# Rounding and splitting of the three weight-column sums in the seven-product MLP groups, with the semaphores between DVE, ACT and PE

A Trainium2 kernel in raw Bass, reviewed for correctness before it was run.

## The reference

~~~python
import math
import jax, jax.numpy as jnp
from jax import lax
import numpy as np
D_MODEL = 2048
BATCH = 1
SEQ = 256
DEPTH = 1
CHUNK = 64
Q_BLOCK = 128
MLA_HEADS = 8
MLA_Q_LORA = 512
MLA_KV_LORA = 256
MLA_NOPE = 128
MLA_ROPE = 64
MLA_V = 128
ROPE_THETA = 10000.0
FOX_HEADS = 8
FOX_HEAD_DIM = 128
D_FF = 4 * D_MODEL
EPS = 1e-6
OFF_CQ = 0
OFF_CKV = OFF_CQ + MLA_Q_LORA
OFF_KR = OFF_CKV + MLA_KV_LORA
OFF_FQ = OFF_KR + MLA_ROPE
OFF_FK = OFF_FQ + FOX_HEADS * FOX_HEAD_DIM
OFF_FV = OFF_FK + FOX_HEADS * FOX_HEAD_DIM
OFF_FF = OFF_FV + FOX_HEADS * FOX_HEAD_DIM
OFF_G = OFF_FF + FOX_HEADS
D_IN = OFF_G + 2 * D_MODEL
kernel_name = "hybrid_mla_fox_gated_block"
def rmsnorm(x, g):
    xf = x.astype(jnp.float32)
    y = xf * lax.rsqrt(jnp.mean(xf * xf, axis=-1, keepdims=True) + EPS)
    return (y * g.astype(jnp.float32)).astype(x.dtype)
def rope_tables(seq_len):
    pos = jnp.arange(seq_len, dtype=jnp.float32)
    inv = 1.0 / (ROPE_THETA ** (jnp.arange(0, MLA_ROPE, 2, dtype=jnp.float32) / MLA_ROPE))
    ang = pos[:, None] * inv[None, :]
    return jnp.cos(ang), jnp.sin(ang)
def apply_rope(x, cos, sin):
    half = x.shape[-1] // 2
    x1, x2 = x[..., :half], x[..., half:]
    c = cos.astype(x.dtype)
    s = sin.astype(x.dtype)
    return jnp.concatenate([x1 * c - x2 * s, x1 * s + x2 * c], axis=-1)
def block_attention(q, k, v, scale, chunk_causal, cum=None):
    B, H, S, Dq = q.shape
    Dv = v.shape[-1]
    nb = S // Q_BLOCK
    qb = q.reshape(B, H, nb, Q_BLOCK, Dq).transpose(2, 0, 1, 3, 4)
    k_pos = jnp.arange(S)
    xs = (jnp.arange(nb), qb)
    if cum is not None:
        cb = cum.reshape(B, H, nb, Q_BLOCK).transpose(2, 0, 1, 3)
        xs = xs + (cb,)
    def one_block(args):
        i, q_blk = args[0], args[1]
        s = jnp.einsum('bhqd,bhkd->bhqk', q_blk, k,
                       preferred_element_type=jnp.float32) * scale
        q_pos = i * Q_BLOCK + jnp.arange(Q_BLOCK)
        if chunk_causal:
            mask = (k_pos // CHUNK)[None, :] <= (q_pos // CHUNK)[:, None]
        else:
            mask = k_pos[None, :] <= q_pos[:, None]
        if cum is not None:
            c_blk = args[2]
            s = s + c_blk[..., :, None] - cum[:, :, None, :]
        s = jnp.where(mask, s, -jnp.inf)
        p = jax.nn.softmax(s, axis=-1)
        return jnp.einsum('bhqk,bhkd->bhqd', p.astype(v.dtype), v)
    out = lax.map(one_block, xs)
    return out.transpose(1, 2, 0, 3, 4).reshape(B, H, S, Dv)
def mla_branch(proj, q_norm, w_uq, kv_norm, w_ukv, cos, sin):
    B, S, _ = proj.shape
    cq = rmsnorm(proj[..., OFF_CQ:OFF_CKV], q_norm)
    q = (cq @ w_uq).reshape(B, S, MLA_HEADS, MLA_NOPE + MLA_ROPE).transpose(0, 2, 1, 3)
    ckv = rmsnorm(proj[..., OFF_CKV:OFF_KR], kv_norm)
    kv = (ckv @ w_ukv).reshape(B, S, MLA_HEADS, MLA_NOPE + MLA_V).transpose(0, 2, 1, 3)
    k_nope, v = kv[..., :MLA_NOPE], kv[..., MLA_NOPE:]
    k_rope = apply_rope(proj[:, None, :, OFF_KR:OFF_FQ], cos, sin)
    q = jnp.concatenate([q[..., :MLA_NOPE], apply_rope(q[..., MLA_NOPE:], cos, sin)], axis=-1)
    k = jnp.concatenate(
        [k_nope, jnp.broadcast_to(k_rope, (B, MLA_HEADS, S, MLA_ROPE))], axis=-1)
    o = block_attention(q, k, v, 1.0 / math.sqrt(MLA_NOPE + MLA_ROPE), chunk_causal=True)
    return o.transpose(0, 2, 1, 3).reshape(B, S, MLA_HEADS * MLA_V)
def fox_branch(proj, f_bias):
    B, S, _ = proj.shape
    def heads(a):
        return a.reshape(B, S, FOX_HEADS, FOX_HEAD_DIM).transpose(0, 2, 1, 3)
    q = heads(proj[..., OFF_FQ:OFF_FK])
    k = heads(proj[..., OFF_FK:OFF_FV])
    v = heads(proj[..., OFF_FV:OFF_FF])
    logf = jax.nn.log_sigmoid((proj[..., OFF_FF:OFF_G] + f_bias).astype(jnp.float32))
    cum = jnp.cumsum(logf, axis=1).transpose(0, 2, 1)
    o = block_attention(q, k, v, 1.0 / math.sqrt(FOX_HEAD_DIM), chunk_causal=False, cum=cum)
    return o.transpose(0, 2, 1, 3).reshape(B, S, FOX_HEADS * FOX_HEAD_DIM)
def setup_inputs(seed: int = 0) -> dict:
    key = jax.random.key(seed)
    ks = jax.random.split(key, 20)
    f32 = jnp.float32
    def w(k, shape, fan_in):
        return jax.random.normal(k, shape, f32) * (fan_in ** -0.5)
    def gain(k, shape):
        return 1.0 + 0.02 * jax.random.normal(k, shape, f32)
    return {
        "x": jax.random.normal(ks[0], (BATCH, SEQ, D_MODEL), f32),
        "attn_norm": gain(ks[1], (DEPTH, D_MODEL)),
        "w_in": w(ks[2], (DEPTH, D_MODEL, D_IN), D_MODEL),
        "fox_f_bias": jax.random.uniform(ks[3], (DEPTH, FOX_HEADS), f32, 1.0, 6.0),
        "q_norm": gain(ks[4], (DEPTH, MLA_Q_LORA)),
        "w_uq": w(ks[5], (DEPTH, MLA_Q_LORA, MLA_HEADS * (MLA_NOPE + MLA_ROPE)), MLA_Q_LORA),
        "kv_norm": gain(ks[6], (DEPTH, MLA_KV_LORA)),
        "w_ukv": w(ks[7], (DEPTH, MLA_KV_LORA, MLA_HEADS * (MLA_NOPE + MLA_V)), MLA_KV_LORA),
        "w_mla_branch": w(ks[8], (DEPTH, MLA_HEADS * MLA_V, D_MODEL), MLA_HEADS * MLA_V),
        "w_fox_branch": w(ks[9], (DEPTH, FOX_HEADS * FOX_HEAD_DIM, D_MODEL), FOX_HEADS * FOX_HEAD_DIM),
        "w_out": w(ks[10], (DEPTH, D_MODEL, D_MODEL), D_MODEL),
        "mlp_norm": gain(ks[11], (DEPTH, D_MODEL)),
        "w_up": w(ks[12], (DEPTH, D_MODEL, D_FF), D_MODEL),
        "w_down": w(ks[13], (DEPTH, D_FF, D_MODEL), D_FF),
        "final_norm": gain(ks[14], (D_MODEL,)),
    }
def reference(x, attn_norm, w_in, fox_f_bias, q_norm, w_uq, kv_norm, w_ukv,
              w_mla_branch, w_fox_branch, w_out, mlp_norm, w_up, w_down, final_norm):
    S = x.shape[1]
    cos, sin = rope_tables(S)
    h = x
    for l in range(DEPTH):
        xn = rmsnorm(h, attn_norm[l])
        proj = xn @ w_in[l]
        y_mla = mla_branch(proj, q_norm[l], w_uq[l], kv_norm[l], w_ukv[l], cos, sin) @ w_mla_branch[l]
        y_fox = fox_branch(proj, fox_f_bias[l]) @ w_fox_branch[l]
        gates = jax.nn.sigmoid(proj[..., OFF_G:])
        g_mla, g_fox = gates[..., :D_MODEL], gates[..., D_MODEL:]
        h = h + (g_mla * y_mla + g_fox * y_fox) @ w_out[l]
        hn = rmsnorm(h, mlp_norm[l])
        u = jnp.square(jax.nn.relu(hn @ w_up[l]))
        h = h + u @ w_down[l]
    return rmsnorm(h, final_norm)
_drawn_inputs = setup_inputs
def setup_inputs(seed=0):
    import zlib
    import numpy as np
    out = dict(_drawn_inputs(seed))
    spreads = {}
    factors = {'attn_norm': 8.0, 'q_norm': 8.0, 'kv_norm': 8.0, 'mlp_norm': 9.471, 'final_norm': 7.739}
    for name, (base, spread) in spreads.items():
        noise = np.random.default_rng([zlib.crc32(name.encode()), seed]).standard_normal(out[name].shape)
        drawn = base * np.exp(spread * noise) if base else spread * noise
        out[name] = __import__('jax').numpy.asarray(drawn.astype(out[name].dtype))
    for name, factor in factors.items():
        out[name] = (out[name] * factor).astype(out[name].dtype)
    return out
~~~

## The kernel before

This version passed the check below.

Parts that the change does not touch are left out, as marked.

~~~python
import math
from contextlib import ExitStack
import numpy as np
import concourse.bass as bass
from concourse import mybir
F32 = mybir.dt.float32
F32R = mybir.dt.float32r
ALU = mybir.AluOpType
ACT = mybir.ActivationFunctionType
AX = mybir.AxisListType
P = 128
D = 2048
T = 256
TB = T // P
CHUNK = 64
HEADS = 8
DH = 128
ROPE = 64
Q_LORA, KV_LORA = 512, 256
D_FF = 4 * D
ROPE_THETA = 10000.0
EPS = 1e-6
KT = D // P
KQ, KKV = Q_LORA // P, KV_LORA // P
OFF_CKV = Q_LORA
OFF_KR = OFF_CKV + KV_LORA
OFF_FQ = OFF_KR + ROPE
OFF_FK = OFF_FQ + HEADS * DH
OFF_FV = OFF_FK + HEADS * DH
OFF_FF = OFF_FV + HEADS * DH
OFF_G = OFF_FF + HEADS
UNIT = 1024
SLABS, WIDE = 2, 512
KEY_SLABS, KEYS = 3, KV_LORA + ROPE + HEADS
RING = 4
WARM_UPS = 5
HALVED, LOADED_HALVED = 5, 2
AHEAD = 6
MLP_PARTS = 2
FF_PART = D_FF // MLP_PARTS
FF_CHUNKS = FF_PART // WIDE
FF_DOUBLES = FF_CHUNKS // 2
CHUNKS = D // WIDE
K_FF = FF_PART // P
FOX_SCALE = 1.0 / math.sqrt(DH)
MLA_SCALE = 1.0 / math.sqrt(DH + ROPE)
MASKED = -3.0e38
KEY_TILES = 3
FF = ROPE
# ... lines 50 to 56 left out
SEVEN = (4, 10)
SUMS = {k: n for n, k in enumerate(SEVEN)}
IN_CHUNK = {k // 4: n for n, k in enumerate(SEVEN)}
# ... lines 60 to 110 left out
GROUPS, N_UNITS = make_groups()
BY = {(gr.name, gr.g): gr for gr in GROUPS}
# ... lines 113 to 128 left out
TURNED = [("cq", 0), ("keys", 0), ("fq", 0), ("fq", 1), ("fk", 0), ("fk", 1),
# ... lines 130 to 132 left out
TURN_NO = {key: n for n, key in enumerate(TURNED)}
SPLIT_NO = {key: n for n, key in enumerate(key for key in TURNED if key[0][:2] in ("cq", "ke", "y_", "w_", "up"))}
TURN_UNITS = {"y": 6, "w": 8}
SCORES_IN = {("gates", 0): 1, ("gates", 1): 2, ("gates", 2): 3,
# ... lines 137 to 190 left out
DUE = make_due()
C_IDENT = 0
C_MASK_FOX = C_IDENT + P
C_MASK_MLA = C_MASK_FOX + 3 * P
C_COS = C_MASK_MLA + 3 * P
C_SIN = C_COS + TB * ROPE
C_ONE = C_SIN + TB * ROPE
C_EPS = C_ONE + 1
C_COUNT = C_EPS + 1
G_Q = 0
G_KV = G_Q + KQ
G_MLP = G_KV + KKV
G_FBIAS = G_MLP + KT
G_COUNT = G_FBIAS + 1
# ... lines 205 to 224 left out
def program(nc, stream, x_t, x_n, consts, gains, final_gain, cum_rows, prob_rows, turn_rows, out_n):
# ... lines 226 to 231 left out
    H = 48 * kib
# ... lines 233 to 249 left out
    A = o + 25 * kib
    x_hl = at("x_hl", A, KT, 2, T, dt=F32R)
    o_mla = at("o_mla", A, HEADS, 2, T, dt=F32R)
    B = A + 32 * kib
# ... lines 254 to 265 left out
    C = B + 32 * kib
# ... lines 267 to 279 left out
    E = C + 32 * kib
# ... lines 281 to 294 left out
    mean_last = at("mean_last", E + 14 * kib + 416, TB)
    turned_h = [turned_at(f"turned_h{i}", place) for i, place in enumerate((E + 9 * kib, C + 20 * kib, C + 24 * kib))]
    qr_hl = at("qr_hl", B + 24 * kib, HEADS // 2, 2, T, dt=F32R)
    prob_blocks = at("prob_blocks", E + 19 * kib, 2 * 3 * P)
    wsum = at("wsum", E + 8 * kib, 3, WIDE)
    wsum_lo = at("wsum_lo", E + 8 * kib, 3, WIDE, dt=F32R)
    wsum_hi = at("wsum_hi", E + 15 * kib, 3, WIDE, dt=F32R)
    assert sbuf0 + E + 22 * kib <= nc.sbuf_usable_end, (sbuf0 + E + 22 * kib, nc.sbuf_usable_end)
    ctx = ExitStack()
    with ctx:
        sem = lambda name: ctx.enter_context(nc.semaphore(name))
        bank = ctx.enter_context(nc.psum_tensor("bank", [P, 8, 512], F32))
# ... lines 307 to 317 left out
        X_PIECES = (slice(0, 2), slice(2, 4), slice(4, 8), slice(8, 12), slice(12, 16))
# ... lines 319 to 330 left out
        latents_squared = sem("latents_squared")
        keys_rotated = sem("keys_rotated")
        queries_rotated = sem("queries_rotated")
        key_rope_ready = sem("key_rope_ready")
        ff_exp = sem("ff_exp")
        ff_ln = sem("ff_ln")
        ff_abs = sem("ff_abs")
        cum_ready = sem("cum_ready")
        cum_stored = sem("cum_stored")
        cum_in = sem("cum_in")
        scored = sem("scored")
        max_ready = sem("max_ready")
        exp_done = sem("exp_done")
        normalized = sem("normalized")
        prob_turned = sem("prob_turned")
        prob_stored = sem("prob_stored")
        prob_in = sem("prob_in")
        mixed = sem("mixed")
        o_hi = sem("o_hi")
        o_split = sem("o_split")
        gate_done = sem("gate_done")
        merged = sem("merged")
        resid_done = sem("resid_done")
        resid_squared = sem("resid_squared")
        positive = sem("positive")
        hidden = sem("hidden")
        sums_done = sem("sums_done")
        sums_hi = sem("sums_hi")
        sums_split = sem("sums_split")
        wsum_pair = sem("wsum_pair")
        wsum_done = sem("wsum_done")
        wsum_rounded = sem("wsum_rounded")
        wsum_split = sem("wsum_split")
        seven_summed = sem("seven_summed")
        p1_copied = sem("p1_copied")
        products_summed = sem("products_summed")
        block_left = sem("block_left")
        totals_done = sem("totals_done")
        blocks_turned = sem("blocks_turned")
        blocks_stored = sem("blocks_stored")
        turned_in = sem("turned_in")
        queries_copied = sem("queries_copied")
        rotary_hi = sem("rotary_hi")
        rotary_split = sem("rotary_split")
        key_hi = sem("key_hi")
        turned_gained = sem("turned_gained")
        turned_hi = sem("turned_hi")
        turned_split = sem("turned_split")
        gained = sem("gained")
        block_summed = sem("block_summed")
        mean_begun = sem("mean_begun")
        half_summed = sem("half_summed")
        mean_added = sem("mean_added")
        final_left = sem("final_left")
        final_right = sem("final_right")
        stored = sem("stored")
        vec_step = sem("vec_step")
        pool_step = sem("pool_step")
        block = ctx.enter_context(nc.Block())
        X_NORM, Q_NORM, KV_NORM, MLP_NORM, LAST_NORM = range(5)
        SEVEN_AT = {gr.u0 + k: len(SEVEN) * gr.n + n for gr in GROUPS if gr.name[:2] == "up" for n, k in enumerate(SEVEN)}
        QUERIES = [key for key in TURNED if key[0] in ("fq", "uq_nope")]
        def query_tile(key):
            return turned_h[{("fq", 1): 1, ("uq_rope", 0): 2}.get(key, 0)][:]
        GAINED = {"cq": (0, G_Q), "keys": (1, G_KV), "w_out": (2, G_MLP)}
        def x_tile(k):
            return x_in[:, KT + T * k:KT + T * k + T]
        def x_columns(piece):
            return slice(KT + T * piece.start if piece.start else 0, KT + T * piece.stop)
        RIGHT_PIECES = [slice(2 * WIDE, 2 * WIDE + WIDE // 2), slice(2 * WIDE + WIDE // 2, 3 * WIDE),
                        slice(3 * WIDE, 4 * WIDE)]
        def slot_of(u):
            return u % RING
        def chunk(g):
            return slice(WIDE * g, WIDE * g + WIDE)
        def half_chunk(g, half):
            return slice(WIDE * g + half * WIDE // 2, WIDE * g + (half + 1) * WIDE // 2)
        def by_token(tile):
            return tile.rearrange("p a k b j -> p k b a j")
# ... lines 410 to 421 left out
        def _(sp):
            for n in range(RING):
                if n < LOADED_HALVED:
                    sp.dma_start(raw[:, n, 0:WIDE], stream[n, :, 0:WIDE]).then_inc(first_loaded[n], 16)
                    sp.dma_start(raw[:, n, WIDE:], stream[n, :, WIDE:]).then_inc(unit_loaded[n], 16)
                else:
                    sp.dma_start(raw[:, n], stream[n]).then_inc(unit_loaded[n], 16)
                c = x_columns(X_PIECES[n + 1])
                sp.dma_start(x_in[:, c], x_t[:, c]).then_inc(x_loaded[n + 1], 16)
            for u in range(RING, N_UNITS):
                sp.wait_ge(unit_split, u - RING + 1)
                sp.dma_start(raw[:, slot_of(u)], stream[u]).then_inc(unit_loaded[slot_of(u)], 16)
                if u == BY["down1", 0].u0 + RING:
                    sp.wait_ge(unit_used, BY["down1", 0].u0)
                    sp.dma_start(gain_rows[:], final_gain.partition_broadcast(P)).then_inc(gain_rows_in, 16)
            for tb in range(TB):
# ... lines 438 to 442 left out
        def _(pool):
# ... lines 444 to 461 left out
            steps = [0]
            def then_wait(ins):
                steps[0] += 1
                ins.then_inc(pool_step, 1)
                pool.wait_ge(pool_step, steps[0])
            def rotate(z, t, cos, sin):
                half = ROPE // 2
                then_wait(nc.gpsimd.tensor_tensor(t[:, :, 0:half], z[:, :, half:], sin[:, :, 0:half], ALU.mult))
                then_wait(nc.gpsimd.tensor_tensor(t[:, :, half:], z[:, :, 0:half], sin[:, :, half:], ALU.mult))
                then_wait(nc.gpsimd.tensor_tensor(z, z, cos, ALU.mult))
                return nc.gpsimd.tensor_tensor(z, z, t, ALU.add)
            cos, sin = (cst[:, c:c + TB * ROPE].rearrange("p (b r) -> p b r", b=TB) for c in (C_COS, C_SIN))
# ... lines 474 to 522 left out
        def _(pe):
# ... lines 524 to 579 left out
                nc.tensor.matmul(bank[:, to], rows(0), w(0), start=first, stop=False)
                nc.tensor.matmul(bank[:, to], rows(0), w(1), start=False, stop=False)
                return nc.tensor.matmul(bank[:, to], rows(1), w(0), start=False, stop=last)
            def double_group(gr, tile, before_unit):
                def rows(k, tb):
                    return lambda part: tile[:, k, part, tb * P:tb * P + P]
                def weights(k, c):
                    return lambda part: hl[:, slot_of(gr.unit[k]), part, c * WIDE:c * WIDE + WIDE]
                begun = set()
                def begin(to):
                    first = to not in begun
                    begun.add(to)
                    if first and to >= 4:
                        pe.wait_ge(products_summed, gr.n)
                    elif first:
                        had = (gr.before, gr.before_right)[to // 2]
                        if had.name[:2] == "up":
                            pe.wait_ge(totals_done, 4 * had.n + to + 1)
                        else:
                            pe.wait_ge(resid_done, RESID0[had.name] + had.g + 1)
                    return first
                def add_to(to, rows, w, last=False):
                    return three_passes(to, rows, w, begin(to), last)
                def seven_products(k):
                    n = SUMS[k]
                    last = n == len(SEVEN) - 1
                    sum_rows = lambda i: lambda part: sums_hl[:, n, i, part]
                    sum_weights = lambda i: lambda part: (wsum_lo if part else wsum_hi)[:, i]
                    if gr.n == 0:
                        pe.wait_ge(sums_split, n + 1)
                    pe.wait_ge(wsum_split, 2 * SEVEN_AT[gr.u0 + k] + 1)
                    add_to(7, sum_rows(2), sum_weights(1), last)
                    add_to(5, sum_rows(0), sum_weights(0), last)
                    pe.wait_ge(wsum_split, 2 * SEVEN_AT[gr.u0 + k] + 2)
                    add_to(6, sum_rows(1), sum_weights(2), last)
                    pe.wait_ge(unit_split, gr.unit[k] + 1)
                    add_to(4, rows(k, 0), weights(k, 0), last).then_inc(seven_summed, 1)
                    add_to(1, rows(k + 1, 1), weights(k, 1)).then_inc(unit_used, 1)
                    pe.wait_ge(unit_split, gr.unit[k + 1] + 1)
                    add_to(0, rows(k + 1, 0), weights(k + 1, 1))
                    add_to(2, sum_rows(3), weights(k + 1, 0)).then_inc(unit_used, 1)
                BANKS = [(0, 0), (1, 0), (0, 1), (1, 1)]
                k = 0
                if gr.before.name[:2] != "up":
                    for c in range(2):
                        for k in range(2):
                            before_unit(k)
                            pe.wait_ge(unit_split, gr.unit[k] + 1)
                            for tb in range(TB):
                                done = add_to(2 * c + tb, rows(k, tb), weights(k, c))
                            if c == 1:
                                done.then_inc(unit_used, 1)
                    k = 2
                while k < gr.units - 2:
                    before_unit(k)
                    if k in SUMS:
                        seven_products(k)
                        k += 2
                        continue
                    pe.wait_ge(unit_split, gr.unit[k] + 1)
                    for tb, c in BANKS:
                        done = add_to(2 * c + tb, rows(k, tb), weights(k, c))
                    done.then_inc(unit_used, 1)
                    k += 1
# ... lines 644 to 651 left out
            def last_group(gr, tile):
# ... lines 653 to 655 left out
                for tb in range(TB):
                    for i in range(ahead, gr.units):
                        pe.wait_ge(unit_split, gr.u0 + i + 1)
                        for s in range(gr.slabs):
                            done = token_products(gr, tile, i, s, tb)
# ... lines 661 to 664 left out
            def scores(i, branch):
# ... lines 666 to 676 left out
                for hh in range(2):
                    c, k = divmod(2 * i + hh, 4)
                    for tb, c0 in ((0, 0), (1, P)):
                        blocks_to = tb + 1
                        dst = bank[:, 4 + hh, c0:c0 + P * blocks_to]
                        qs = slice(P * tb, P * tb + P)
                        keys = lambda tile: tile[:, :, k, 0:blocks_to].rearrange("p a b j -> p b a j")
                        if branch == "fox":
# ... lines 685 to 778 left out
        @block.scalar
        def _(act):
            def x_to_hi(k):
                for n, piece in enumerate(X_PIECES):
                    if piece.start == k:
                        act.wait_ge(x_loaded[n], 16)
                nc.scalar.activation(x_hl[:, k, 0], x_tile(k), ACT.Copy, scale=x_in[:, k:k + 1]).then_inc(x_hi, 1)
            def unit_to_hi(u):
                slot = slot_of(u)
                loaded = (u // RING + 1) * 16
                if u >= RING:
                    act.wait_ge(unit_used, u - RING + 1)
                if u < HALVED:
                    if u == 0:
                        x_to_hi(0)
                    if u < LOADED_HALVED:
                        act.wait_ge(first_loaded[u], 16)
                    else:
                        act.wait_ge(unit_loaded[slot], loaded)
                    nc.scalar.activation(hl[:, slot, 0, 0:WIDE], raw[:, slot, 0:WIDE], ACT.Copy).then_inc(first_hi, 1)
                    if u == 0:
                        x_to_hi(1)
                    act.wait_ge(unit_loaded[slot], loaded)
                    nc.scalar.activation(hl[:, slot, 0, WIDE:], raw[:, slot, WIDE:], ACT.Copy).then_inc(unit_hi, 1)
                    return
                if u in SEVEN_AT:
                    act.wait_ge(wsum_done, SEVEN_AT[u] + 1)
                act.wait_ge(unit_loaded[slot], loaded)
                nc.scalar.activation(hl[:, slot, 0], raw[:, slot], ACT.Copy).then_inc(unit_hi, 1)
            def weight_sums_to_hi(n):
                act.wait_ge(wsum_pair, n + 1)
                nc.scalar.activation(wsum_hi[:, 0:2], wsum[:, 0:2], ACT.Copy).then_inc(wsum_rounded, 1)
                act.wait_ge(wsum_done, n + 1)
                nc.scalar.activation(wsum_hi[:, 2], wsum[:, 2], ACT.Copy).then_inc(wsum_rounded, 1)
            def root(norm, sums, d):
                nc.scalar.activation(std_col[:, norm], sums, ACT.Sqrt, scale=1.0 / d,
                                     bias=cst[:, C_EPS:C_EPS + 1]).then_inc(std_done, 1)
            def squares(gr, i, cols):
                act.wait_ge(unit_used, gr.last + 1)
                for tb in range(TB):
                    nc.scalar.activation(square[:, tb, 0:cols], bank[:, gr.pair + tb, 0:cols], ACT.Square,
                                         accum_out=latent_sq[:, i, tb:tb + 1]).then_inc(latents_squared, 1)
            def exps(i):
                act.wait_ge(max_ready, i + 1)
                for hh in range(2):
                    for q, piece in ((0, slice(0, 1)), (1, slice(1, 3))):
                        c = 2 * q + hh
                        nc.scalar.activation(prob[:, hh, piece], prob[:, hh, piece], ACT.Exp,
                                             bias=cols[:, 1, c:c + 1],
                                             accum_out=cols[:, 2, c:c + 1]).then_inc(exp_done, 1)
            def out_hi(i):
                dst = o_fox if i < 4 else o_mla
                act.wait_ge(mixed, i + 1)
                h = 2 * (i % 4)
                nc.scalar.activation(dst[:, h:h + 2, 0], bank[:, 6].rearrange("p (h t) -> p h t", h=2),
                                     ACT.Copy).then_inc(o_hi, 1)
            def gate_chunk(gr):
                act.wait_ge(unit_used, gr.last + 1)
                func = ACT.Copy if gr.g < 4 else ACT.Sigmoid
                if gr.g == 7:
                    act.wait_ge(blocks_turned, TURN_NO["uq_rope", 0] + 1)
                for tb in range(TB):
                    ins = nc.scalar.activation(gate[:, gr.g, tb], bank[:, gr.pair + tb], func,
                                               scale=rstd_col[:, X_NORM, tb:tb + 1])
# ... lines 843 to 847 left out
            def copy_p1(gr):
                act.wait_ge(seven_summed, len(SEVEN) * (gr.n + 1))
                if gr.n:
                    act.wait_ge(blocks_turned, TURN_NO["up0", 0] + 2 * gr.n)
                nc.scalar.activation(hid[:, 1], bank[:, 4], ACT.Copy).then_inc(p1_copied, 1)
            def hidden_squares(piece):
                d, c = piece.of.n, piece.c
# ... lines 855 to 859 left out
            def row_sums_to_hi(n):
                act.wait_ge(sums_done, n + 1)
                nc.scalar.activation(sums_hl[:, n, :, 0], sums[:, n, :, 1], ACT.Copy).then_inc(sums_hi, 1)
            def turned_to_hi(gr):
                back, dst, k0, tiles = turn_split(gr)
# ... lines 865 to 868 left out
                nc.scalar.activation(tiles_of(dst, k0, 0, tiles), by_token(back)[:, 0:tiles],
                                     ACT.Copy).then_inc(turned_hi, 1)
            def square_chunk(gr, norm):
                act.wait_ge(resid_done, RESID0[gr.name] + gr.g + 1)
# ... lines 873 to 910 left out
            def copy_queries(gr):
                act.wait_ge(turned_in, 4 * 16 * (TURN_NO[gr.name, gr.g] + 1))
                if gr.name == "uq_rope":
                    act.wait_ge(unit_used, BY["uq_nope", 1].last + 1)
                    for hh in range(2):
                        r = slice(ROPE * hh, ROPE * hh + ROPE)
                        ins = nc.scalar.activation(in_order(qr_hl[r, :, hh]), by_token(query_tile(("uq_rope", 0)))[r],
                                                   ACT.Copy).then_inc(rotary_hi, 1)
                    return
                dst = {"fq": fq, "uq_nope": qn}[gr.name][:, 4 * gr.g:4 * gr.g + 4]
                nc.scalar.activation(dst.rearrange("p k (b a j) -> p k b a j", b=TB, a=4), by_token(query_tile((gr.name, gr.g))),
                                     ACT.Copy).then_inc(queries_copied, 1)
            def forget_exp():
                act.wait_ge(ff_abs, 1)
# ... lines 925 to 928 left out
            for u in range(N_UNITS):
# ... lines 930 to 933 left out
                for what, g in DUE[u]:
# ... lines 935 to 951 left out
                    elif what == "keys turned":
                        turned_to_hi(BY["keys", 0])
                        r = slice(0, ROPE)
                        nc.scalar.activation(in_order(kr_high[r].unsqueeze(1)), by_token(turned_k)[r, KEY_TILES - 1:],
                                             ACT.Copy).then_inc(key_hi, 1)
                    elif what == "queries turned":
                        copy_queries(g)
# ... lines 959 to 970 left out
            for tb in range(TB):
# ... lines 972 to 985 left out
                for i in range(2):
                    nc.scalar.activation(final[:, tb, chunk(i)], final[:, tb, chunk(i)], ACT.Copy,
                                         scale=rstd_col[:, LAST_NORM, tb:tb + 1]).then_inc(final_left, 1)
                for i in range(2):
# ... lines 990 to 992 left out
        def _(dve):
            steps = [0]
            def then_wait(ins):
                steps[0] += 1
                ins.then_inc(vec_step, 1)
                dve.wait_ge(vec_step, steps[0])
            def x_to_lo(k):
                dve.wait_ge(x_hi, k + 1)
                nc.vector.scalar_tensor_tensor(
                    x_hl[:, k, 1], x_tile(k), x_in[:, k:k + 1],
                    x_hl[:, k, 0].bitcast(F32), ALU.mult, ALU.subtract).then_inc(x_split, 1)
            def unit_to_lo(u):
                slot = slot_of(u)
                if u < HALVED:
                    if u == 0:
                        x_to_lo(0)
                    dve.wait_ge(first_hi, u + 1)
                    nc.vector.tensor_tensor(hl[:, slot, 1, 0:WIDE], raw[:, slot, 0:WIDE],
                                            hl[:, slot, 0, 0:WIDE].bitcast(F32), ALU.subtract).then_inc(first_split, 1)
                    if u == 0:
                        x_to_lo(1)
                    dve.wait_ge(unit_hi, u + 1)
                    nc.vector.tensor_tensor(hl[:, slot, 1, WIDE:], raw[:, slot, WIDE:],
                                            hl[:, slot, 0, WIDE:].bitcast(F32), ALU.subtract).then_inc(unit_split, 1)
                    return
                dve.wait_ge(unit_hi, u + 1)
                nc.vector.tensor_tensor(hl[:, slot, 1], raw[:, slot], hl[:, slot, 0].bitcast(F32),
                                        ALU.subtract).then_inc(unit_split, 1)
            def weight_sums(u):
                n, a, b = SEVEN_AT[u], slot_of(u), slot_of(u + 1)
                dve.wait_ge(unit_loaded[a], (u // RING + 1) * 16)
                dve.wait_ge(unit_loaded[b], (u // RING + 1) * 16)
                if n:
                    dve.wait_ge(seven_summed, n)
                nc.vector.tensor_tensor(wsum[:, 0:2], raw[:, a, WIDE:].unsqueeze(1).broadcast_to([P, 2, WIDE]),
                                        raw[:, a:b + 1, 0:WIDE], ALU.add).then_inc(wsum_pair, 1)
                dve.wait_ge(wsum_pair, n + 1)
                then_wait(nc.vector.tensor_tensor(wsum[:, 2], wsum[:, 0], raw[:, b, 0:WIDE], ALU.add))
                nc.vector.tensor_tensor(raw[:, a, WIDE:], wsum[:, 2], raw[:, b, WIDE:], ALU.add).then_inc(wsum_done, 1)
                for i, c in enumerate((slice(0, 2), slice(2, 3))):
                    dve.wait_ge(wsum_rounded, 2 * n + i + 1)
                    nc.vector.tensor_tensor(wsum_lo[:, c], wsum[:, c], wsum_hi[:, c].bitcast(F32),
                                            ALU.subtract).then_inc(wsum_split, 1)
            def row_sums(gr):
                n, back = IN_CHUNK[gr.g], by_token(turned[:, SPLIT_NO[gr.name, gr.g] % 2])
                i = SEVEN[n] - 4 * gr.g
                to = lambda s: sums[:, n, s, 1].rearrange("p (a j) -> p a j", a=4)
                dve.wait_ge(turned_gained, GAINED[gr.name][0] + gr.g + 1)
                then_wait(nc.vector.tensor_tensor(to(0), back[:, i, 1], back[:, i + 1, 1], ALU.subtract))
                nc.vector.tensor_tensor(to(2), back[:, i, 1], back[:, i, 0], ALU.subtract)
                then_wait(nc.vector.tensor_tensor(to(1), back[:, i, 0], to(0), ALU.subtract))
                nc.vector.tensor_tensor(to(3), back[:, i + 1, 0], to(1), ALU.subtract).then_inc(sums_done, 1)
            def row_sums_to_lo(n):
                dve.wait_ge(sums_hi, n + 1)
                nc.vector.tensor_tensor(sums_hl[:, n, :, 1], sums[:, n, :, 1], sums_hl[:, n, :, 0].bitcast(F32),
                                        ALU.subtract).then_inc(sums_split, 1)
            def sum_products(gr):
                dve.wait_ge(p1_copied, gr.n + 1)
                then_wait(nc.vector.tensor_tensor(hid[:, 0], bank[:, 6], hid[:, 1], ALU.subtract))
                then_wait(nc.vector.tensor_tensor(hid[:, 2], hid[:, 0], bank[:, 7], ALU.add))
                nc.vector.tensor_tensor(hid[:, 3:5], hid[:, 0:3:2],
                                        bank[:, 5].unsqueeze(1).broadcast_to([P, 2, WIDE]),
                                        ALU.add).then_inc(products_summed, 1)
            def totals(gr):
                dve.wait_ge(products_summed, gr.n + 1)
                dve.wait_ge(block_left, 3 * gr.n + 1)
                nc.vector.tensor_tensor(hid[:, 1], bank[:, 0], hid[:, 1], ALU.add).then_inc(totals_done, 1)
                dve.wait_ge(block_left, 3 * gr.n + 2)
                nc.vector.tensor_tensor(hid[:, 2], bank[:, 1], hid[:, 2], ALU.subtract).then_inc(totals_done, 1)
                dve.wait_ge(block_left, 3 * gr.n + 3)
                nc.vector.tensor_tensor(hid[:, 3], bank[:, 2], hid[:, 3], ALU.add).then_inc(totals_done, 1)
                dve.wait_ge(unit_used, gr.last + 1)
                nc.vector.tensor_tensor(hid[:, 4], bank[:, 3], hid[:, 4], ALU.add).then_inc(totals_done, 1)
# ... lines 1066 to 1073 left out
            def latent_norms():
                x_col = rstd_col[:, X_NORM]
                dve.wait_ge(latents_squared, 2 * TB)
                for i, d in enumerate((Q_LORA, KV_LORA)):
                    ins = nc.vector.scalar_tensor_tensor(mean_qkv[:, i], latent_sq[:, i], 1.0 / d, x_col,
                                                         ALU.mult, ALU.mult)
                then_wait(ins)
                x_both = x_col.unsqueeze(1).broadcast_to([P, 2, TB])
                nc.vector.tensor_tensor(mean_qkv[:], mean_qkv[:], x_both, ALU.mult).then_inc(mean_scaled, 1)
                dve.wait_ge(std_done, KV_NORM + 1)
                both = rstd_col[:, Q_NORM:KV_NORM + 1]
                then_wait(nc.vector.reciprocal(both, std_col[:, Q_NORM:KV_NORM + 1]))
                nc.vector.tensor_tensor(both, both, x_both, ALU.mult).then_inc(rstd_col_done, 2)
                dve.wait_ge(rstd_col_done, KV_NORM + 1)
# ... lines 1088 to 1091 left out
            def take_latents():
                queries, keys = BY["cq", 0], BY["keys", 0]
                scale_rows(full, queries.pair, slice(0, Q_LORA), rstd_col[:, Q_NORM]).then_inc(token_out, 1)
                dve.wait_ge(zeroed, 2)
                scale_rows(key_rows[:, :, 0:KV_LORA], keys.pair, slice(0, KV_LORA), rstd_col[:, KV_NORM])
                scale_rows(key_rows[:, :, KV_LORA:KEYS], keys.pair, slice(KV_LORA, KEYS),
                           rstd_col[:, X_NORM]).then_inc(token_out, 1)
                dve.wait_ge(token_out, queries.n + 1)
                turn_blocks(queries, full[:])
            def take_rotary_keys():
                r, f = slice(0, ROPE), slice(FF, FF + HEADS)
                dve.wait_ge(turned_in, 4 * 16 * (TURN_NO["keys", 0] + 1))
                third = by_token(turned_k)[:, KEY_TILES - 1]
# ... lines 1105 to 1112 left out
                for tb in range(TB):
                    ins = nc.vector.tensor_scalar(row(ff_a[f])[:, tb], third[f, tb],
                                                  gain[f, G_FBIAS:G_FBIAS + 1], None, ALU.add)
                then_wait(ins)
                then_wait(nc.vector.scalar_tensor_tensor(ff_b[f], ff_a[f], -1.0, ff_a[f], ALU.mult, ALU.max))
                nc.vector.tensor_scalar(ff_a[f], ff_a[f], 0.0, None, ALU.min).then_inc(ff_abs, 1)
                dve.wait_ge(ff_abs, 1)
            def rotary_queries_to_lo():
                back = by_token(query_tile(("uq_rope", 0)))
                for hh in range(2):
                    dve.wait_ge(rotary_hi, hh + 1)
                    r, other = (slice(ROPE * n, ROPE * n + ROPE) for n in (hh, 1 - hh))
                    nc.vector.tensor_tensor(in_order(qr_hl[other, :, hh]), back[r], in_order(qr_hl[r, :, hh]).bitcast(F32),
                                            ALU.subtract).then_inc(rotary_split, 1)
            def forget_sums():
                f = slice(FF, FF + HEADS)
                dve.wait_ge(ff_ln, 1)
                then_wait(nc.vector.tensor_tensor(ff_a[f], ff_a[f], ff_b[f], ALU.subtract))
                nc.vector.tensor_tensor_scan(ff_c[f], cst[f, C_ONE:C_ONE + 1].broadcast_to([HEADS, T]), ff_a[f], 0.0,
                                             ALU.mult, ALU.add).then_inc(cum_ready, 1)
            def maxima(i):
# ... lines 1134 to 1138 left out
                if i < 4:
                    dve.wait_ge(cum_in, 32)
                    for hh in range(2):
                        h = 2 * i + hh
                        for tb, piece in ((0, slice(0, 1)), (1, slice(1, 3))):
                            cs = slice(piece.start * P, piece.stop * P)
                            ins = nc.vector.scalar_tensor_tensor(
                                prob[:, hh, piece].rearrange("p k q -> p (k q)"), bank[:, 4 + hh, cs],
                                cum_q[:, h, tb:tb + 1], cum_k[:, h, 0:cs.stop - cs.start], ALU.add, ALU.subtract)
                    then_wait(ins)
                    mask = cst[:, C_MASK_FOX:C_MASK_FOX + P].unsqueeze(1).unsqueeze(1).broadcast_to([P, 2, 2, P])
                    then_wait(nc.vector.tensor_tensor(prob[:, :, 0:3:2], prob[:, :, 0:3:2], mask, ALU.add))
                else:
                    mask = cst[:, C_MASK_MLA:C_MASK_MLA + 3 * P].unsqueeze(1).broadcast_to([P, 2, 3 * P])
                    then_wait(nc.vector.tensor_tensor(prob[:].rearrange("p h k q -> p h (k q)"), bank[:, 4:6, 0:3 * P],
                                                      mask, ALU.add))
                nc.vector.tensor_reduce(cols[:, 0, 0:2], prob[:, :, 0], AX.X, ALU.max)
                then_wait(nc.vector.tensor_reduce(cols[:, 0, 2:4], prob[:, :, 1:3].rearrange("p h k q -> p h (k q)"),
                                                  AX.X, ALU.max))
                nc.vector.tensor_scalar(cols[:, 1], cols[:, 0], -1.0, None, ALU.mult).then_inc(max_ready, 1)
            def normalize(i):
                dve.wait_ge(exp_done, 4 * (i + 1))
                then_wait(nc.vector.reciprocal(cols[:, 3], cols[:, 2]))
                for hh in range(2):
                    for q, piece in ((0, slice(0, 1)), (1, slice(1, 3))):
# ... lines 1164 to 1172 left out
            def out_lo(i):
# ... lines 1174 to 1176 left out
                nc.vector.tensor_tensor(dst[:, h:h + 2, 1], bank[:, 6].rearrange("p (h t) -> p h t", h=2),
                                        dst[:, h:h + 2, 0].bitcast(F32), ALU.subtract).then_inc(o_split, 1)
            turns = [0]
            def turn_blocks(gr, tile, tiles=4):
# ... lines 1181 to 1198 left out
            def turned_to_lo(gr):
# ... lines 1200 to 1202 left out
                nc.vector.tensor_tensor(tiles_of(dst, k0, 1, tiles), src, tiles_of(dst, k0, 0, tiles).bitcast(F32),
                                        ALU.subtract).then_inc(turned_split, 1)
            def square_rms():
                dve.wait_ge(resid_squared, TB * CHUNKS)
                then_wait(nc.vector.tensor_reduce(mean_col[:, 0], chunk_sq[:, 0], AX.X, ALU.add))
                then_wait(nc.vector.tensor_scalar(mean_col[:, 0], mean_col[:, 0], 1.0 / D, EPS, ALU.mult, ALU.add))
                nc.vector.reciprocal(rstd_col[:, MLP_NORM], mean_col[:, 0]).then_inc(rstd_col_done, 1)
                dve.wait_ge(rstd_col_done, MLP_NORM + 1)
# ... lines 1211 to 1269 left out
            for u in range(N_UNITS):
# ... lines 1271 to 1274 left out
                for what, g in DUE[u]:
# ... lines 1276 to 1283 left out
                    elif what == "x norm":
# ... lines 1285 to 1287 left out
                        dve.wait_ge(rstd_col_done, X_NORM + 1)
                        then_wait(nc.vector.tensor_scalar(x_col_fox[:], rstd_col[:, X_NORM], FOX_SCALE, None, ALU.mult))
                    elif what == "latent norms":
                        latent_norms()
# ... lines 1292 to 1327 left out
            dve.wait_ge(resid_squared, TB * (CHUNKS + g))
            then_wait(nc.vector.tensor_reduce(mean_col[:, 1], chunk_sq[:, 1, :, 0:g], AX.X, ALU.add))
            nc.vector.tensor_scalar(mean_col[:, 1], mean_col[:, 1], 1.0 / D, EPS, ALU.mult,
                                    ALU.add).then_inc(mean_begun, 1)
# ... lines 1332 to 1377 left out
def kernel(x, attn_norm, w_in, fox_f_bias, q_norm, w_uq, kv_norm, w_ukv,
# ... lines 1379 to 1395 left out
    aps = [nc.dram_tensor(k, v.shape, F32, kind="ExternalInput").ap() for k, v in arrays.items()]
    for name, shape in (("cum_rows", (HEADS, T)), ("prob_rows", (2, P, 2 * 3 * P)),
                        ("turn_rows", (2, P, TB * WIDE))):
        aps.append(nc.dram_tensor(name, shape, F32, kind="Internal").ap())
    out_n = nc.dram_tensor("out_n", (P, TB, D), F32, kind="ExternalOutput").ap()
# ... lines 1401 to 1405 left out
~~~

## The change

The three sums of weight columns used by the seven-product scheme are to be rounded to their high part by one ScalarE copy, and their low part formed by one VectorE subtraction, instead of two of each. A new semaphore, `wsum_three`, tells ScalarE that all three sums are ready, so the copy need not wait until the fourth sum has been written back into `raw`. The counts of `wsum_rounded` and `wsum_split` drop from two to one per trip, and TensorE takes a single wait for all three split sums.

~~~diff
--- before.py
+++ after.py
@@ -357,8 +357,9 @@
         sums_done = sem("sums_done")
         sums_hi = sem("sums_hi")
         sums_split = sem("sums_split")
         wsum_pair = sem("wsum_pair")
+        wsum_three = sem("wsum_three")
         wsum_done = sem("wsum_done")
         wsum_rounded = sem("wsum_rounded")
         wsum_split = sem("wsum_split")
         seven_summed = sem("seven_summed")
@@ -606,12 +607,11 @@
                     sum_rows = lambda i: lambda part: sums_hl[:, n, i, part]
                     sum_weights = lambda i: lambda part: (wsum_lo if part else wsum_hi)[:, i]
                     if gr.n == 0:
                         pe.wait_ge(sums_split, n + 1)
-                    pe.wait_ge(wsum_split, 2 * SEVEN_AT[gr.u0 + k] + 1)
+                    pe.wait_ge(wsum_split, SEVEN_AT[gr.u0 + k] + 1)
                     add_to(7, sum_rows(2), sum_weights(1), last)
                     add_to(5, sum_rows(0), sum_weights(0), last)
-                    pe.wait_ge(wsum_split, 2 * SEVEN_AT[gr.u0 + k] + 2)
                     add_to(6, sum_rows(1), sum_weights(2), last)
                     pe.wait_ge(unit_split, gr.unit[k] + 1)
                     add_to(4, rows(k, 0), weights(k, 0), last).then_inc(seven_summed, 1)
                     add_to(1, rows(k + 1, 1), weights(k, 1)).then_inc(unit_used, 1)
@@ -805,12 +805,10 @@
                     act.wait_ge(wsum_done, SEVEN_AT[u] + 1)
                 act.wait_ge(unit_loaded[slot], loaded)
                 nc.scalar.activation(hl[:, slot, 0], raw[:, slot], ACT.Copy).then_inc(unit_hi, 1)
             def weight_sums_to_hi(n):
-                act.wait_ge(wsum_pair, n + 1)
-                nc.scalar.activation(wsum_hi[:, 0:2], wsum[:, 0:2], ACT.Copy).then_inc(wsum_rounded, 1)
-                act.wait_ge(wsum_done, n + 1)
-                nc.scalar.activation(wsum_hi[:, 2], wsum[:, 2], ACT.Copy).then_inc(wsum_rounded, 1)
+                act.wait_ge(wsum_three, n + 1)
+                nc.scalar.activation(wsum_hi[:], wsum[:], ACT.Copy).then_inc(wsum_rounded, 1)
             def root(norm, sums, d):
                 nc.scalar.activation(std_col[:, norm], sums, ACT.Sqrt, scale=1.0 / d,
                                      bias=cst[:, C_EPS:C_EPS + 1]).then_inc(std_done, 1)
             def squares(gr, i, cols):
@@ -1026,14 +1024,13 @@
                     dve.wait_ge(seven_summed, n)
                 nc.vector.tensor_tensor(wsum[:, 0:2], raw[:, a, WIDE:].unsqueeze(1).broadcast_to([P, 2, WIDE]),
                                         raw[:, a:b + 1, 0:WIDE], ALU.add).then_inc(wsum_pair, 1)
                 dve.wait_ge(wsum_pair, n + 1)
-                then_wait(nc.vector.tensor_tensor(wsum[:, 2], wsum[:, 0], raw[:, b, 0:WIDE], ALU.add))
+                nc.vector.tensor_tensor(wsum[:, 2], wsum[:, 0], raw[:, b, 0:WIDE], ALU.add).then_inc(wsum_three, 1)
+                dve.wait_ge(wsum_three, n + 1)
                 nc.vector.tensor_tensor(raw[:, a, WIDE:], wsum[:, 2], raw[:, b, WIDE:], ALU.add).then_inc(wsum_done, 1)
-                for i, c in enumerate((slice(0, 2), slice(2, 3))):
-                    dve.wait_ge(wsum_rounded, 2 * n + i + 1)
-                    nc.vector.tensor_tensor(wsum_lo[:, c], wsum[:, c], wsum_hi[:, c].bitcast(F32),
-                                            ALU.subtract).then_inc(wsum_split, 1)
+                dve.wait_ge(wsum_rounded, n + 1)
+                nc.vector.tensor_tensor(wsum_lo[:], wsum[:], wsum_hi[:].bitcast(F32), ALU.subtract).then_inc(wsum_split, 1)
             def row_sums(gr):
                 n, back = IN_CHUNK[gr.g], by_token(turned[:, SPLIT_NO[gr.name, gr.g] % 2])
                 i = SEVEN[n] - 4 * gr.g
                 to = lambda s: sums[:, n, s, 1].rearrange("p (a j) -> p a j", a=4)
~~~

## The check

The check is the build for the chip, then a run in the instruction-level simulator with its race detector on. The run must end, and the outputs must be finite and agree with the reference within bounds. The ways it can end:

A. it passes
B. a data race: two accesses to the same memory (SBUF, PSUM or DRAM) that nothing orders, a PSUM bank conflict among them
C. a semaphore race: a wait that different increments can meet, or an increment or clear that is not ordered with a wait and can change what the wait sees
D. deadlock or hang: instructions wait on each other for ever, whether the build finds the cycle, the simulator stops, or the run times out
E. NaN or inf turns up in an output or on the way
F. wrong values: finite, but they differ from the reference by more than the check allows
G. a read of memory that was never written or still holds another tile's data, or an access out of bounds
H. the build refuses the kernel: no space, an operand or instruction that the hardware rules do not allow, or a check of the builder such as low-precision accumulation
I. the chip stops the program with an error

## The review, before the run

**Counts.** For each trip n, DVE increments `wsum_pair`, `wsum_three`, `wsum_done` and `wsum_split` once, and ACT increments `wsum_rounded` once.
- - The waits are `wsum_pair >= n+1`, `wsum_three >= n+1` on both ACT and DVE, `wsum_done >= SEVEN_AT[u] + 1` on ACT, `wsum_rounded >= n+1`, and `wsum_split >= SEVEN_AT[...] + 1`.
- With two MLP parts of four double groups and two sevens each, n runs 0..15 and every semaphore ends at 16.
- All old factors `2 * n` in the shown code are gone. Each semaphore has one incrementing engine, so no wait can be met by a different increment.

**Deadlock.** DVE posts `wsum_three` and then `wsum_done` before it blocks on `wsum_rounded`.
- ACT needs only `wsum_three` in `weight_sums_to_hi`, and `wsum_done` in `unit_to_hi`. Either call order on ACT is satisfied without `wsum_rounded`.
- PE loses one wait and gains none. It now starts banks 7 and 5 after all three splits, which costs time only.

**ACT reading `wsum`.** `wsum[:, 0:2]` completes before DVE passes `dve.wait_ge(wsum_pair, n + 1)`. `wsum[:, 2]` carries `wsum_three` itself. The one copy of `wsum[:]` therefore sees all three slabs finished.

**Reuse of `wsum_hi` and `wsum_lo`.** PE reads both for trip n-1 in banks 7, 5 and 6, before the matmul that increments `seven_summed`.
- DVE waits `seven_summed >= n` before the pair op, and `wsum_three` follows it. ACT's new write is thus behind PE's old reads.
- DVE's old read of `wsum_hi` is behind `wsum_split`, which PE waited for.

**In-place split.** `wsum_lo` and `wsum` both start at `E + 8 * kib`, with the same shape and element size. The subtraction reads and writes the same element, and ACT's read has ended at `wsum_rounded`.
- `wsum_hi` covers E+15 to E+21 KiB and `wsum` covers E+8 to E+14 KiB, so the two do not overlap.
- The overlap of `wsum_hi` with `prob_blocks` at E+19 KiB is old and belongs to an earlier phase.

**Least trusted place.** The op `raw[:, a, WIDE:] = wsum[:, 2] + raw[:, b, WIDE:]` reads `wsum[:, 2]`, and the next DVE op now overwrites that slab through `wsum_lo[:]`.
- Before, ACT's second copy waited `wsum_done`, so `wsum_rounded >= 2n+2` implied that the read had completed. Now `wsum_rounded` depends only on `wsum_three`, which precedes the read.
- What remains is program order on one engine: a write after a read. The Trainium skill's page "VectorE: DVE Perf Modes" measures a hazard only for a same-engine read after a write. The later op's writes follow the earlier op's reads in the in-order stream.
- The time margin is also wide. The `raw` op is 512 fp32 elements, about 0.7 µs. The ACT copy of 1536 elements at 0.833 ns plus 186 ns is about 1.5 µs, and it starts at about the same time.
- A detector that demands a semaphore for every same-engine pair would still report it. The `then_wait` between the `ff_b` op and the in-place `ff_a` minimum shows the same hazard covered elsewhere.

**`raw` hazards.** The pair op's read of `raw[:, a, WIDE:]` is behind `wsum_pair` before that half is overwritten. ACT's conversion still waits `wsum_done`, and `unit_to_lo` waits `unit_hi`. The DMA refill waits `unit_split`, issued later on DVE.

**Shapes and build.** `[P, 3, 512]` fp32 on both engines, contiguous, with all SBUF operands starting at partition 0. One more semaphore is added to the list in the shown code. No PSUM access is added, and the output dtype is unchanged.

**Numerics.** Each element gets the same rounding and the same subtraction as before. PE's order of accumulation into each bank is unchanged.

Chances: A 0.57, B 0.33, C 0.02, D 0.03, E 0.01, F 0.02, G 0.01, H 0.01, I 0.00.

Forecast: A

## The result

The version failed with a data race.

~~~text
RaceCondition: Single-core race (core 0)
WRITE(wsum_lo_113) without proper synchronization with prior op READ(wsum_112) which is DVE instruction #440, but this WRITE is only synchronized with DVE instructions through #439.
Prior Instruction I-10574 : DVE TensorTensor wait:S[wsum_three]>=1 out=[dt.float32@raw_49_set+512:[[4096, 128], [1, 512]]] in=[dt.float32@wsum_112_set+1024:[[1536, 128], [1, 512]], dt.float32@raw_49_set+1536:[[4096, 128], [1, 512]]] op=AluOpType.add  update:S[wsum_done]++1
Current Instruction I-10576 : DVE TensorTensor wait:S[wsum_rounded]>=1 out=[dt.float32r@wsum_lo_113_set:[[1536, 128], [1, 1536]]] in=[dt.float32@wsum_112_set:[[1536, 128], [1, 1536]], dt.float32@wsum_hi_114_set:[[1536, 128], [1, 1536]]] op=AluOpType.subtract  update:S[wsum_split]++1
~~~

## The repair

A later version passed the same check. Against the failing version:

~~~diff
--- before.py
+++ after.py
@@ -1022,18 +1022,19 @@
                 dve.wait_ge(unit_loaded[b], (u // RING + 1) * 16)
                 if n:
                     dve.wait_ge(seven_summed, n)
                 nc.vector.tensor_tensor(wsum[:, 0:2], raw[:, a, WIDE:].unsqueeze(1).broadcast_to([P, 2, WIDE]),
                                         raw[:, a:b + 1, 0:WIDE], ALU.add).then_inc(wsum_pair, 1)
                 dve.wait_ge(wsum_pair, n + 1)
                 nc.vector.tensor_tensor(wsum[:, 2], wsum[:, 0], raw[:, b, 0:WIDE], ALU.add).then_inc(wsum_three, 1)
                 dve.wait_ge(wsum_three, n + 1)
                 nc.vector.tensor_tensor(raw[:, a, WIDE:], wsum[:, 2], raw[:, b, WIDE:], ALU.add).then_inc(wsum_done, 1)
+                dve.wait_ge(wsum_done, n + 1)
                 dve.wait_ge(wsum_rounded, n + 1)
                 nc.vector.tensor_tensor(wsum_lo[:], wsum[:], wsum_hi[:].bitcast(F32), ALU.subtract).then_inc(wsum_split, 1)
             def row_sums(gr):
                 n, back = IN_CHUNK[gr.g], by_token(turned[:, SPLIT_NO[gr.name, gr.g] % 2])
                 i = SEVEN[n] - 4 * gr.g
                 to = lambda s: sums[:, n, s, 1].rearrange("p (a j) -> p a j", a=4)
                 dve.wait_ge(turned_gained, GAINED[gr.name][0] + gr.g + 1)
                 then_wait(nc.vector.tensor_tensor(to(0), back[:, i, 1], back[:, i + 1, 1], ALU.subtract))
                 nc.vector.tensor_tensor(to(2), back[:, i, 1], back[:, i, 0], ALU.subtract)
~~~

## Why

**The fault.** Two VectorE ops in `weight_sums` touch the same bytes, and after the change no semaphore orders the second after the first. The first reads the third sum and writes the fourth back into `raw`:

`nc.vector.tensor_tensor(raw[:, a, WIDE:], wsum[:, 2], raw[:, b, WIDE:], ALU.add).then_inc(wsum_done, 1)`

The next one writes `wsum_lo[:]`. Both `wsum` and `wsum_lo` are placed at `E + 8 * kib`, so this write lands on `wsum[:, 2]`, which the first op reads.

**How it was ordered before.** The old low-part op for slab 2 waited for `wsum_rounded` to reach `2 * n + 2`. ScalarE made that increment only after `act.wait_ge(wsum_done, n + 1)`. Since `wsum_done` is posted when the `raw` op completes, the wait on `wsum_rounded` also told VectorE that its own `raw` op was finished. The old write to slabs 0 and 1 could go earlier, because the `raw` op does not read them.

**What the change removed.** ScalarE now waits for `wsum_three`, posted by the op that writes `wsum[:, 2]`, one op earlier. `dve.wait_ge(wsum_rounded, n + 1)` therefore proves the pair op, the third-slab op and the ScalarE copy. It does not prove the `raw` op, and `weight_sums` has no wait of its own for `wsum_done`. At the same time the write grew from slab 2 alone to all three slabs.

**The message.** The prior instruction reads `wsum_112_set+1024`. With 512 elements per slab, offset 1024 is slab 2. The current instruction writes 1536 elements of `wsum_lo_113_set`, which covers that slab. The printed waits are at 1 (`wsum_three` on the prior instruction, `wsum_rounded` on the current one), and the code waits for `n + 1`, so this is trip n = 0. The reader is VectorE instruction #440 and the writer is synchronised only through #439. In code order the op before the reader is the one that posts `wsum_three`, which fits #439, though the tool does not print that instruction.

The same lines run on every later trip, so trip 0 is simply the first report.

**The repair.** It adds one line before the subtraction:

`dve.wait_ge(wsum_done, n + 1)`

`wsum_done` is incremented once per trip by the `raw` op alone, so reaching `n + 1` means that this trip's read is complete. This is a real ordering, not a silenced check: the write now starts only after the read has ended.

It adds no deadlock. The `raw` op stands before the wait in the same stream, and the wait just ahead of that op is on `wsum_three`, which VectorE posts itself. The kept `dve.wait_ge(wsum_rounded, n + 1)` still covers ScalarE's read of `wsum` and its write of `wsum_hi`.

ScalarE's copy still waits only for `wsum_three`, so the earlier start that the change aimed at is kept.

The rest of the change, namely the halved counts, the single wait on TensorE and the whole-tile copy, plays no part in the fault. The repaired version keeps all of it and passed.

**Not settled.** No run shows wrong values from the unordered pair, and no run shows what the extra wait costs in time.

## On a chip

Nothing shown settles it: the Trainium skill's page "VectorE: DVE Perf Modes" measures stale data for a same-engine read after a write, and gives no measurement for a write after a read. By its rates and those of the ScalarE page, the `raw` op takes about 0.7 µs and the ScalarE copy that must precede the write about 1.5 µs, both released by `wsum_three`, so harm looks unlikely. That is a margin of time and not an ordering; an overtaken read would put a wrong fourth weight sum into `raw`.

## The review in hindsight

The review found the exact pair and the lost edge. It wrote "Now `wsum_rounded` depends only on `wsum_three`, which precedes the read", gave B a chance of 0.33, and then forecast A.

The step that went wrong comes after "What remains is program order on one engine: a write after a read." It took the skill page's silence about write after read for safety, and added a time margin, which a race detector does not weigh. The check asks whether a semaphore orders the two accesses.

The code pointed to the answer, and the review itself named the place. The `then_wait` around the `ff_b` op is followed by an op that reads and writes `ff_a` and does not touch `ff_b`. Between those two ops the hazard that wait covers is a write to `ff_a` after a read of it on the same engine. The pair op's read of `raw[:, a, WIDE:]` is likewise behind a wait on `wsum_pair` before VectorE overwrites that half, though the read of `wsum[:, 0]` needs that wait too.

The review listed the `ff_a` case as a reason for doubt and did not let it decide. The version that passed had also ordered this very pair, by way of `wsum_done` and ScalarE.

## What to carry to other kernels

When a wait is moved to an earlier semaphore, list every access that the old semaphore ordered, including the waiting engine's own earlier ops reached through another engine. A round trip through ScalarE can be the only thing that orders two VectorE ops. Where two tiles share an address, check a write through one name against reads through the other, and count a VectorE write after a VectorE read as unordered for this race detector unless a wait or an explicit drain shows that the read has ended.
